# A change to a kernel

A Trainium2 kernel in Tile. Each change is traced through the code before it is run; then its result is given, and at the end why.

## The inputs

From the reference program:

~~~python
D_MODEL = 1024
BATCH = 1
SEQ = 2048
DEPTH = 2
GRID_W = 64
CTX_LEN = 256
HEAD_DIM = 64
A_HEADS = 4
A_KV_HEADS = 2
B_HEADS = 4
B_QK_DIM = HEAD_DIM // 2
C_HEADS = 4
NA_KH = 8
NA_KW = 16
S5_GROUPS = 16
S5_GROUP_CH = 16
S5_STATE = 64
S5_DT_MIN = 1e-3
S5_DT_MAX = 1e-1
A_WIDTH = A_HEADS * HEAD_DIM
A_KV_WIDTH = A_KV_HEADS * HEAD_DIM
B_WIDTH = B_HEADS * HEAD_DIM
C_WIDTH = C_HEADS * HEAD_DIM
S5_WIDTH = S5_GROUPS * S5_GROUP_CH
MIX_WIDTH = A_WIDTH + B_WIDTH + C_WIDTH + S5_WIDTH
IN_SIZES = (A_WIDTH, A_KV_WIDTH, A_KV_WIDTH, A_WIDTH,
            B_WIDTH, B_WIDTH, B_WIDTH, B_WIDTH,
            C_WIDTH, C_WIDTH, C_WIDTH, C_WIDTH,
            S5_WIDTH, S5_WIDTH)
IN_WIDTH = sum(IN_SIZES)
IN_SPLITS = tuple(int(s) for s in np.cumsum(IN_SIZES)[:-1])
Q_BLOCK = 128
ROPE_BASE = 10000.0
RMS_EPS = 1e-6
LN_EPS = 1e-5
DEEPNORM_ALPHA = (2 * DEPTH) ** 0.25
DEEPNORM_BETA = (8 * DEPTH) ** -0.25
kernel_name = "hybrid_parallel_heads_dit_block"
~~~

The reference program's inputs, by name, type and shape:

~~~text
x: float32 [1, 2048, 1024]
c: float32 [1, 1024]
ctx: float32 [1, 256, 1024]
c_ctx: float32 [1024]
w_ada: float32 [2, 1024, 3072]
b_ada: float32 [2, 3072]
w_in: float32 [2, 1024, 3328]
w_out: float32 [2, 1024, 1024]
ln_g: float32 [2, 1024]
ln_b: float32 [2, 1024]
qn_g: float32 [2, 64]
kn_g: float32 [2, 64]
lam_q1: float32 [2, 32]
lam_k1: float32 [2, 32]
lam_q2: float32 [2, 32]
lam_k2: float32 [2, 32]
subln_g: float32 [2, 64]
na_rpb: float32 [2, 4, 15, 31]
s5_a_re: float32 [2, 2, 16, 64]
s5_a_im: float32 [2, 2, 16, 64]
s5_log_dt: float32 [2, 2, 16]
s5_b_re: float32 [2, 2, 16, 64, 16]
s5_b_im: float32 [2, 2, 16, 64, 16]
s5_c_re: float32 [2, 2, 16, 16, 64]
s5_c_im: float32 [2, 2, 16, 16, 64]
s5_d: float32 [2, 256]
w_glu: float32 [2, 256, 512]
~~~

## The kernel

This version passes the check below. Parts that the changes do not touch are left out, as marked.

~~~python
import math
from contextlib import ExitStack, contextmanager
import numpy as np
import concourse.bass as bass
import concourse.tile as tile
from concourse import mybir
F32 = mybir.dt.float32
F32R = mybir.dt.float32r
I32 = mybir.dt.int32
AF = mybir.ActivationFunctionType
OP = mybir.AluOpType
AX = mybir.AxisListType
D = 1024
NK = D // 128
NLAT = 16
NCTX = 2
NT = NLAT + NCTX
DEPTH = 2
KEYS = NT * 128
ALPHA = (2 * DEPTH) ** 0.25
# ... lines 21 to 23 left out
LCH = 16
# ... lines 25 to 28 left out
def ap_of(t, dims, offset=0):
# ... lines 30 to 34 left out
class Beside:
    def __init__(self, prev, per):
        self.prev, self.per, self.sub = prev, per, []
        self.free, self.w, self.mm, self.read, self.keys = False, False, False, False, False
        self.wait, self.end = [None] * 5, [False] * 5
    def step(self, i):
        while not self.end[i]:
            if self.wait[i] is not None:
                if not self.wait[i]():
                    return False
                self.wait[i] = None
            try:
                self.wait[i] = next(self.streams[i])
            except StopIteration:
                self.end[i] = True
                return False
            if self.wait[i] is None:
                return True
        return False
class Fill:
    def __init__(self):
        self.q, self.t, self.light, self.draining, self.merged = [], 0, False, False, False
    def go(self, *streams):
        while self.q and all(self.q[0].end):
            self.q.pop(0)
        return any(s.step(i) for s in self.q[:1 if self.draining else 2] for i in streams)
    def pe(self, n=1):
        for _ in range(n):
            self.go(0)
    def act(self):
        self.go(1, 3)
    def dve(self):
        for s in self.q[:2]:
            while s.sub:
                s.sub.pop(0)()
        self.go(2)
    def keys(self, per=2):
        if self.q and not self.q[0].keys and self.q[0].per <= per:
            self.q[0].step(4)
    def keys_copy(self):
        if self.q and self.q[0].keys:
            self.q[0].step(4)
    def drain(self, s):
        self.draining = True
        while not all(s.end):
# ... lines 80 to 83 left out
            self.keys()
# ... lines 85 to 88 left out
class Net:
    def __init__(self, tc, io, outer):
        self.tc, self.nc, self.io, self.es = tc, tc.nc, io, outer
    def pool(self, es, name, bufs=1, space=None):
        kw = {} if space is None else {"space": space}
        if space is None:
            kw["reuse_waits"] = "tile"
        return es.enter_context(self.tc.tile_pool(name=name, bufs=bufs, **kw))
    def consts(self):
        nc, io = self.nc, self.io
        c = self.c = self.pool(self.es, "consts")
        self.dram = self.pool(self.es, "scratch", space=bass.MemoryType.DRAM)
        self.psum = self.pool(self.es, "psum", space=bass.MemoryType.PSUM)
        jp = c.tile([128, 128], I32, name="jp")
        nc.gpsimd.iota(jp, pattern=[[1, 128]], base=0, channel_multiplier=-1)
        self.ident = c.tile([128, 128], F32, name="ident")
        nc.vector.tensor_scalar(self.ident, jp, 0.0, None, op0=OP.is_equal)
# ... lines 106 to 110 left out
        nc.vector.tensor_add(self.fold, self.ident[:, 0:64], self.ident[:, 64:128])
        self.half = c.tile([128, 64], F32, name="half")
        nc.vector.memset(self.half, 0.5)
        self.two = c.tile([128, 64], F32, name="two")
        nc.vector.memset(self.two, 2.0)
        self.mod = [c.tile([128, 24, 2], F32, name=f"mod{l}") for l in range(DEPTH)]
        self.bT = [c.tile([128, 24], F32, name=f"bT{l}") for l in range(DEPTH)]
        for l in range(DEPTH):
            nc.sync.dma_start(self.bT[l], io["b_ada_t"][l])
        self.coef = [c.tile([128, 2, 2, 16], F32, name=f"coef{l}") for l in range(DEPTH)]
        self.cs = c.tile([128, NK, 2], F32, name="cs")
        cc = c.tile([128, NK, 2], F32, name="cc")
        nc.sync.dma_start(cc, io["cc"])
        th = c.tile([128, NK, 2], F32, name="th")
        nc.scalar.activation(th, cc, AF.Tanh, scale=0.5)
        nc.vector.scalar_tensor_tensor(self.cs, th, 1.0, cc, op0=OP.add, op1=OP.mult)
        nc.vector.tensor_scalar(self.cs, self.cs, 0.5, None, op0=OP.mult)
        dr = self.dram
        self.hT = {(l, t): dr.tile([128, NK, 128], F32, name=f"hT{l}_{t}") for l in range(DEPTH) for t in range(NT)}
        self.x1 = {t: dr.tile([128, D], F32, name=f"x1_{t}") for t in range(NT)}
        self.dg = {t: dr.tile([128, 256], F32, name=f"dg_{t}") for t in range(NT)}
        self.y = {(l, t): dr.tile([128, D], F32, name=f"y{l}_{t}")
                  for l in range(DEPTH) for t in range(NT if l == 0 else NLAT)}
    @contextmanager
    def stage(self):
        with self.tc.tile_pool(name="st", bufs=1, space=bass.MemoryType.PSUM, reuse_waits="tile") as self.st:
            yield
    def ps_s(self, i, cols=512):
        return self.st.tile([128, cols], F32, name=("sx", "sy", "sz")[i])
    def ps_r(self, cols=512):
        return self.st.tile([128, cols], F32, name="s", bufs=3)
    def ps_d(self, cols=512):
        return self.st.tile([128, cols], F32, name="d", bufs=2)
    def ps_tr(self, cols=512):
        return self.psum.tile([128, cols], F32, name="tr")
    def ps_pj(self, cols=512):
# ... lines 147 to 162 stand in the diff
        j = int(t >= NLAT)
        for k in range(NK):
            if k % 2 == 0:
                nc.vector.tensor_scalar(dst[:, k, :], src[k], sc[:, k, j:j + 1], sh[:, k, j:j + 1],
                                        op0=OP.mult, op1=OP.add)
            else:
                nc.scalar.activation(dst[:, k, :], src[k], AF.Identity, bias=sh[:, k, j:j + 1],
                                     scale=sc[:, k, j:j + 1])
    def split(self, h, solo, later=None):
        nc = self.nc
        H = self.hp.tile([128, NK, 128], F32R, name="hH", bufs=2)
        L = self.hp.tile([128, NK, 128], F32R, name="hL", bufs=2)
        nc.scalar.activation(H, h, AF.Copy)
        a = 3 if solo else NK
        nc.gpsimd.tensor_tensor(L[:, :a], h[:, :a], H[:, :a], op=OP.subtract)
        rest = lambda: nc.vector.tensor_tensor(L[:, a:], h[:, a:], H[:, a:], op=OP.subtract)
        if solo:
            later.append(rest) if later is not None else rest()
        return H, L
    def load_w(self, p, src, segs, ncols, width):
        nc = self.nc
        WH, WL = [], []
        for k in range(NK):
            self.split_w(p, self.load_wk(p, src, segs, width, k), ncols, width, k, WH, WL, nc.vector)
        return WH, WL
    def load_wk(self, p, src, segs, width, k, name="wst"):
        st = p.tile([128, width], F32, name=name, bufs=2 if name == "wst" else 1)
        o = 0
        for c0, n in segs:
            self.nc.sync.dma_start(st[:, o:o + n], src[k * 128:(k + 1) * 128, c0:c0 + n])
            o += n
        return st
    def split_w(self, p, st, ncols, width, k, WH, WL, eng):
        nc = self.nc
        wh = p.tile([128, width], F32R, name=f"WH{k}")
        if eng is nc.gpsimd:
            eng.tensor_copy(wh[:, :ncols], st[:, :ncols])
        else:
            nc.scalar.activation(wh[:, :ncols], st[:, :ncols], AF.Copy)
# ... lines 202 to 205 left out
    def mm3(self, ps, H, L, WH, WL, c0, c1):
        for k in range(NK):
            self.mm3k(ps, H, L, WH, WL, c0, c1, k)
    def mm3k(self, ps, H, L, WH, WL, c0, c1, k):
# ... lines 210 to 212 left out
        nc.tensor.matmul(ps, L[:, k, :], WH[k][:, c0:c1], start=False, stop=(k == NK - 1))
# ... lines 214 to 216 left out
    def load_h(self, l, t, first=False):
        h = self.hp.tile([128, NK, 128], F32, name="hT", bufs=2)
        self.nc.sync.dma_start(h, self.io["xT"][t] if first else self.hT[l, t])
        return h
    def sweep(self, l, segs, cols, ctx_cols, epi, first=False, solo=False):
        nc = self.nc
        ncols = sum(n for _, n in segs)
        WH, WL = self.load_w(self.wp, self.io["w_in"][l], segs, ncols, 384)
        self.ps_k = self.ps_pj
        late = ()
        for t, (c0, c1) in self.sweep_tiles(l, cols, ctx_cols):
            h = self.load_h(l, t, first)
            if first:
                self.modulate(l, t, h, [h[:, k, :] for k in range(NK)])
                nc.sync.dma_start(self.hT[l, t], h)
            H, L = self.split(h, solo)
            ps = self.ps_r() if solo else self.ps_pj()
# ... lines 234 to 242 left out
    def sweep_beside(self, prev, F, l, segs, cols, ctx_cols, epi, begin):
        ncols = sum(n for _, n in segs)
        tiles = self.sweep_tiles(l, cols, ctx_cols)
# ... lines 246 to 248 left out
        WH, WL, split, es, at = [], [], {}, {}, {}
        S = Beside(prev, per)
# ... lines 251 to 254 left out
        def pe():
            yield lambda: S.prev is None or S.prev.read
            for n, ts in enumerate(groups):
                c0, c1 = ts[0][1]
                yield lambda: (n < 1 or ("read", n - 1) in at) and n * per in split
                ps = self.ps_pj(ncols * len(ts))
                for i, (t, _) in enumerate(ts):
                    yield lambda: n * per + i in split and not S.sub
                    H, L = split.pop(n * per + i)
                    for k in range(NK):
                        if n == 0 and i == 0:
                            yield weights(k)
                        self.mm3k(ps[:, i * ncols + c0:i * ncols + c1], H, L, WH, WL, c0, c1, k)
                        if k == NK - 1:
                            at["mm", n * per + i] = F.t
                            if i == len(ts) - 1:
                                S.mm = n == N - 1
                                es[n] = epi([t for t, _ in ts], ps)
                        yield None
        def load():
            yield lambda: ("wl", 1) in at and (S.prev is None or S.prev.mm)
            for j in range(len(tiles)):
                yield lambda: j < 2 or ("mm", j - 2) in at
                split[j] = self.split(self.load_h(l, tiles[j][0]), F.light, S.sub)
                yield None
        def act():
            st = {}
            def fetch(k):
                if k < NK:
                    third = k % 3 == 2
                    st[k] = self.load_wk(self.ap if third else self.wp, self.io["w_in"][l], segs, 384, k,
                                         "wst3" if third else "wst")
                    at["w", k] = F.t
            yield lambda: S.prev is None or S.prev.w
            for k in range(3):
                fetch(k)
            yield lambda: S.prev is None or S.prev.mm
            for k in range(NK):
                yield since("w", k)
                self.split_w(self.wp, st.pop(k), ncols, 384, k, WH, WL, self.nc.gpsimd)
                fetch(k + 3)
                S.w = k == NK - 1
                at["wl", k] = F.t
                yield None
            yield lambda: S.free
            begin()
            for n in range(N):
                yield lambda: n in es and (n < 2 or ("ks", n - 2) in at)
                x = None
                while x != "dve":
                    x = next(es[n])
                    if ("read", n) not in at:
                        at["read", n] = F.t
                        S.read = n == N - 1
                    if x == "dve":
                        at["act", n] = F.t
                    yield None
# ... lines 312 to 321 left out
        def keys():
            for n in range(N):
                yield since("ks", n)
                next(es[n])
                S.keys = True
                at["kt", n] = F.t
                yield None
                for _ in es.pop(n):
                    pass
                S.keys = False
                yield None
        S.streams = pe(), act(), dve(), load(), keys()
        return S
    def gate_tanh(self, src, gain=None):
        nc = self.nc
        th = self.ep.tile([128, int(np.prod(src.shape[1:]))], F32, name="gth")
        if len(src.shape) > 2:
            th = th.rearrange("p (t c) -> p t c", t=src.shape[1])
        nc.scalar.activation(th, src, AF.Tanh, scale=0.5)
        if gain is not None:
            if len(src.shape) > 2:
                gain = gain[:, None, :].to_broadcast(list(src.shape))
            nc.gpsimd.tensor_tensor(src, src, gain, op=OP.mult)
        return th
    def gates(self, dst, src, th):
        self.nc.vector.scalar_tensor_tensor(dst, th, 1.0, src, op0=OP.add, op1=OP.mult)
# ... lines 348 to 365 left out
    def proj_a(self, l, kv, run):
        nc, io = self.nc, self.io
        nq = NT if l == 0 else NLAT
        U = dict(col=128 * kv)
        def begin():
            u = self.ua
            U["v"] = u.tile([128, NT, 64], F32, name="a_v")
            U["q"], U["gt"] = (u.tile([128, nq, 128], F32, name=n) for n in ("a_q", "a_gt"))
            U["kst"] = u.tile([128, KEYS], F32R, name="a_kst")
            U["k2"] = k2 = u.tile([128, KEYS], F32R, name="a_k2")
            nc.vector.memset(k2[64:65, :].bitcast(F32), 1.0)
            U["gain"] = gain = self.ep.tile([128, 192], F32, name="gain", bufs=1)
            nc.sync.dma_start(gain, io["qk_gain"][l][None, :].to_broadcast([128, 192]))
        def epi(ts, ps):
            v, q, gt, kst, k2, gain = (U[n] for n in ("v", "q", "gt", "kst", "k2", "gain"))
# ... lines 381 to 387 left out
            nc.scalar.activation(pe[:, c0:c1], ps[:, c0:c1], AF.Copy)
            nc.scalar.activation(v[:, t, :], ps[:, 320:384], AF.Copy)
# ... lines 390 to 402 left out
            if t < NLAT:
                tab = e.tile([128, 2, 64], F32, name="tab")
                nc.sync.dma_start(tab, io["rope_a"][t])
                x = self.rope(None, x, 3, tab, 2, 16)
            if full:
                nc.gpsimd.tensor_tensor(q[:, t, :].rearrange("p (h d) -> p h d", d=64),
                                        x[:, :128].rearrange("p (h d) -> p h d", d=64),
                                        rs[:, :2, None].to_broadcast([128, 2, 64]), op=OP.mult)
            k = e.tile([128, 64], F32, name="kf", bufs=1)
            nc.gpsimd.tensor_tensor(k, x[:, 128:], rs[:, nh - 1:nh].to_broadcast([128, 64]), op=OP.mult)
# ... lines 413 to 419 left out
            tr = self.ps_k(128)
            nc.tensor.transpose(tr, ks.rearrange("p a b -> p (a b)"), self.ident)
            yield
            s = slice(t * 128, (t + 1) * 128)
            nc.scalar.activation(kst[:, s], tr, AF.Copy)
            nc.scalar.activation(k2[0:64, s], tr[0:64], AF.Copy)
        return U, run(l, [(128 * kv, 128), (256 + 64 * kv, 64), (512 + 128 * kv, 128), (384 + 64 * kv, 64)], (0, 384),
                      (128, 384), epi, begin)
    def proj_b(self, l, h, run):
        nc, io = self.nc, self.io
        nq = NT if l == 0 else NLAT
        U = dict(kind="b", maps=2, col=256 + 64 * h, kst=lambda m: U["k"][:, m, :])
        def begin():
            U["k"] = self.ub.tile([128, 2, KEYS], F32R, name="b_kst")
            U["q"] = self.ub.tile([128, nq, 64], F32, name="b_q")
            U["v"], U["gt"] = self.slot(nq)
        def epi(ts, ps):
            v, q, gt, kst = (U[n] for n in ("v", "q", "gt", "k"))
# ... lines 438 to 443 left out
            if full:
                nc.scalar.activation(pe[:, :, :64], ps[:, :, :64], AF.Copy, scale=32 ** -0.5)
            nc.scalar.activation(pe[:, :, 64:c1], ps[:, :, 64:c1], AF.Copy)
            nc.scalar.activation(v[:, t:t + n, :], ps[:, :, 192:256], AF.Copy)
# ... lines 448 to 452 left out
            if t < NLAT:
                tab = e.tile([128, 2, 2, 32], F32, name="tab")[:, :n]
                nc.sync.dma_start(tab, io["rope_b"][t:t + n].rearrange("t p a w -> p t a w"))
# ... lines 456 to 465 left out
            k4 = k.rearrange("p t (h d) -> p (t h) d", d=32)[:, :, None, :].to_broadcast([128, 2 * n, 2, 32])
# ... lines 467 to 470 left out
            tr = self.ps_k(n * 256).rearrange("p (m t c) -> p m t c", m=2, t=n)
            for i in range(n):
                for m in range(2):
                    nc.tensor.transpose(tr[:, m, i], ks[:, i, m], self.ident)
            yield
            nc.scalar.activation(kst[:, :, t * 128:(t + n) * 128], tr.rearrange("p m t c -> p m (t c)"), AF.Copy)
        return U, run(l, [(b0 + 64 * h, 64) for b0 in (768, 1024, 1536, 1280)], (0, 256), (64, 256), epi, begin)
    def proj_c(self, l, h, s, run):
        nc, io = self.nc, self.io
        nq = NT if l == 0 else NLAT
        U = dict(kind="c", maps=1, col=512 + 64 * h, kst=lambda m: U["k"])
        def begin():
            U["v"], U["gt"] = self.slot(nq)
            if s == "a":
                U["k"] = self.uc.tile([128, KEYS], F32R, name="c_kst")
                U["q"] = self.uc.tile([128, nq, 64], F32, name="c_q")
            else:
                U["k"] = self.ub.tile([128, 2, KEYS], F32R, name="b_kst")[:, 0]
                U["q"] = self.ub.tile([128, nq, 64], F32, name="b_q")
            bias = self.uc.tile([128, 25, 64], F32, name="bias" + s)
            U["bias"], U["bin"] = bias, bin_ = bias[:, 0:16], bias[:, 16:25]
            nc.sync.dma_start(bias, io["rpb"][l][:, h])
            cm = self.ep.tile([128, 64], F32, name="cmk", bufs=1)
            nc.sync.dma_start(cm, io["cmask"])
            nc.gpsimd.tensor_tensor(bias, bias, cm[:, None, :].to_broadcast([128, 16, 64]), op=OP.add)
            nc.gpsimd.tensor_copy(bin_, bias[:, 3:12, :])
            nc.gpsimd.memset(bin_[0:64, 8, :], -BIG)
            nc.gpsimd.memset(bin_[64:128, 0, :], -BIG)
        def epi(ts, ps):
            v, q, gt, kst = (U[n] for n in ("v", "q", "gt", "k"))
# ... lines 501 to 506 left out
            if full:
                nc.scalar.activation(q[:, t:t + n, :], ps[:, :, :64], AF.Copy, scale=0.125)
            nc.scalar.activation(pe[:, :, 64:c1], ps[:, :, 64:c1], AF.Copy)
            nc.scalar.activation(v[:, t:t + n, :], ps[:, :, 192:256], AF.Copy)
# ... lines 511 to 521 left out
            tr = self.ps_k(n * 128)
            for i in range(n):
                nc.tensor.transpose(tr[:, i * 128:(i + 1) * 128], ks[:, i].rearrange("p a b -> p (a b)"), self.ident)
            yield
            nc.scalar.activation(kst[:, t * 128:(t + n) * 128], tr, AF.Copy)
        return U, run(l, [(b0 + 64 * h, 64) for b0 in (1792, 2048, 2560, 2304)], (0, 256), (64, 256), epi, begin)
    def attend_a(self, l, G):
# ... lines 529 to 534 left out
        def maxima(b):
# ... lines 536 to 539 left out
            def first(i):
                qv = q[:, ts[i], :].rearrange("p (h d) -> p h d", h=2)
                xh = p.tile([128, 2, 2, 64], F32, name="qn", bufs=4)
                xl = p.tile([128, 2, 65], F32, name="xl")
                nc.gpsimd.tensor_tensor(xh.bitcast(F32R), qv[:, :, None, :].to_broadcast([128, 2, 2, 64]),
                                        self.one[:, :, None, None].to_broadcast([128, 2, 2, 64]), op=OP.mult)
                nc.gpsimd.tensor_tensor(xl[:, :, 0:64], qv, xh[:, :, 0, :], op=OP.subtract)
                tr = self.ps_tr(256)
                for h in range(2):
                    nc.tensor.transpose(tr[:, h * 128:(h + 1) * 128], xh[:, h].rearrange("p a b -> p (a b)"),
                                        self.ident)
                nc.scalar.activation(Q[0][:, :, i * 128:(i + 1) * 128], tr.rearrange("p (h n) -> p h n", h=2), AF.Copy)
                X.append(xl)
            def last(i):
                tr = self.ps_tr(256)
                for h in range(2):
                    nc.tensor.transpose(tr[:65, h * 128:(h + 1) * 128], X[i][:, h, :], self.ident)
                nc.scalar.activation(Q[1][0:65, :, i * 128:(i + 1) * 128], tr[0:65].rearrange("p (h n) -> p h n", h=2),
                                     AF.Copy)
            first(0)
            yield
            for i in range(len(ts)):
                if i + 1 < len(ts):
                    first(i + 1)
                for h in range(2):
# ... lines 565 to 567 left out
                    for j, (k0, wk) in enumerate(runs):
# ... lines 569 to 578 left out
        def finish(ts, acc, ends, w):
            lp = self.ps_tr(w)
            for h in range(2):
                for e, src in enumerate(ends):
                    nc.tensor.matmul(lp[h * 64:(h + 1) * 64, :], self.two, src[:, h, :w], start=(e == 0),
# ... lines 584 to 589 left out
            tr = self.ps_tr(w)
            n = len(ts)
            for i in range(n):
                nc.tensor.transpose(tr[:, i * 128:(i + 1) * 128], yT[:, i * 128:(i + 1) * 128], self.ident)
            yo = p.tile([128, 4, 128], F32, name="PT", bufs=7)
            nc.vector.tensor_tensor(yo[:, :n], tr.rearrange("p (n d) -> p n d", d=128), gt[:, ts[0]:ts[0] + n, :],
                                    op=OP.mult)
            for i, t in enumerate(ts):
                nc.sync.dma_start(self.y[l, t][:, G["col"]:G["col"] + 128], yo[:, i])
        with self.tc.manual_schedule(engines=ORDERED):
            for _ in maxima(0):
                pass
            done = None
            for b, ts in enumerate(blocks):
# ... lines 604 to 606 left out
                Q = Qs.pop(b)
                ahead = maxima(b + 1) if b + 1 < len(blocks) else iter(())
# ... lines 609 to 619 left out
                def value(x):
                    PT = PTs.pop(x)
# ... lines 622 to 632 left out
                for x in range(n):
                    score(x)
                    if x == 1 and done:
                        for _ in done:
                            pass
                        done = None
                    if x:
                        if acc is None:
# ... lines 641 to 648 left out
                if done:
                    for _ in done:
                        pass
                done = finish(ts, acc, sums, w)
                next(done)
            for _ in done:
# ... lines 655 to 667 left out
    def attend(self, l, G, F):
# ... lines 669 to 674 left out
        def prep_q(ts):
            for t in ts:
                x = pre[t] = p.tile([128, 2, 128], F32, name="qn", bufs=4)
                if maps == 1:
                    xv = x.rearrange("p r (s d) -> p r s d", s=2)
                    src = G["q"][:, t, None, :].to_broadcast([128, 2, 64])
                    hi, lo = xv[:, 0], xv[:, 1]
                    one = self.one[:, :, None].to_broadcast([128, 2, 64])
                else:
                    xv = x.rearrange("p m (r s d) -> p m r s d", r=2, s=2)
                    src = G["q"][:, t, :].rearrange("p (m d) -> p m d", m=2)[:, :, None, :].to_broadcast([128, 2, 2, 32])
                    hi, lo = xv[:, :, :, 0, :], xv[:, :, :, 1, :]
                    one = self.one[:, :, None, None].to_broadcast([128, 2, 2, 32])
                nc.gpsimd.tensor_tensor(hi.bitcast(F32R), src, one, op=OP.mult)
                nc.gpsimd.tensor_tensor(lo, src, hi, op=OP.subtract)
        def prep(ts):
            tr = self.ps_tr(256 * len(ts))
            q2 = p.tile([128, 2, 2, 128], F32R, name="qs")
            for i, t in enumerate(ts):
                x = pre.pop(t)
                for m in range(2):
                    nc.tensor.transpose(tr[:, (i * 2 + m) * 128:(i * 2 + m + 1) * 128], x[:, m, :], self.ident)
                qs[t] = q2[:, i]
            nc.scalar.activation(q2[:, :len(ts)].rearrange("p a m n -> p (a m n)"), tr, AF.Copy)
        def scores(t, m, part=None):
# ... lines 700 to 702 left out
            for j, (s, c, o0, k0, w) in enumerate(r["mm"]):
                if part in (None, c):
                    for x, lt in enumerate(r["ops"]):
                        nc.tensor.matmul(s[:, o0:o0 + w], lt, r["ks"][:, k0:k0 + w], start=(x == 0),
                                         stop=(x == len(r["ops"]) - 1))
        def begin(t, m):
# ... lines 709 to 716 left out
            else:
# ... lines 718 to 722 left out
                for j, w in enumerate((1024, 512, 768) if ncol > 1024 else (ncol,)):
# ... lines 724 to 726 left out
            for k0, w in runs:
                c = next(j for j, x in enumerate(tiles) if x[1] <= o < x[2])
# ... lines 729 to 732 left out
        def maxes(t, m):
            r = R[t, m]
            tiles, ncol, sm = r.pop("tiles"), r["ncol"], r["sm"]
            mx, nm = sm[:, 0:5], sm[:, 5:6]
            if kind == "c" and t < NLAT:
# ... lines 738 to 740 left out
                bias = G["bin"] if 2 <= t <= 13 else G["bias"][:, {0: 7, 1: 5, 14: 3, 15: 1}[t]:][:, :8, :]
                nc.vector.tensor_tensor_reduce(sb[:, :nw], s[:, :nw], bias.rearrange("p a b -> p (a b)"), scale=1.0,
# ... lines 743 to 745 left out
            else:
                for j, (s, _, _) in enumerate(tiles):
# ... lines 748 to 756 left out
        def exp(t, m, j):
            r = R[t, m]
            if j < r["n"]:
                src, a, b = r["exps"][j]
                nc.scalar.activation(r["P"](a, b), src, AF.Exp, bias=r["sm"][:, 5:6], accum_out=r["sm"][:, 6 + j:7 + j])
# ... lines 762 to 786 left out
        def trans(t, g):
# ... lines 788 to 791 left out
            tr = r["tr", g] = self.ps_tr() if maps == 2 or g == 0 or t == steps[-1] else self.ps_s(2)
            for j, (kt, c, w) in enumerate(grp):
                nc.tensor.transpose(tr[:w, j * 128:(j + 1) * 128], r["P"](c, c + w), self.ident)
        def evac(t, g):
# ... lines 796 to 800 left out
            tr = r.pop(("tr", g))
# ... lines 802 to 805 left out
            for w, x, y in spans:
                nc.scalar.activation(PT[:w, x:y], tr[:w, x * 128:y * 128].rearrange("p (a b) -> p a b", b=128), AF.Copy)
        def pv(t, g):
# ... lines 809 to 813 left out
            PT = R[t, 0].pop(("PT", g))
            for j, (kt, c, w) in enumerate(grp):
# ... lines 816 to 819 left out
        def ycopy(t):
            ys = R[t, 0]["ys"] = p.tile([128, 128], F32, name="ys")
            nc.scalar.activation(ys, acc.pop(t), AF.Copy)
# ... lines 823 to 826 left out
        def norm(t):
            r = R[t, 0]
            yy = p.tile([128, 64], F32, name="yy")
            nc.scalar.activation(yy, r["y"], AF.Copy, scale=r["sm"][:, 12:13])
# ... lines 831 to 836 left out
        def finish(t):
            r = R.pop((t, 0))
            R.pop((t, 1), None)
# ... lines 840 to 861 left out
        for i in range(n + (3 if maps == 2 else 2)):
            if maps == 2:
# ... lines 864 to 924 left out
                if i % 2:
                    F.keys()
# ... lines 927 to 932 left out
                if i % 2 == 0:
                    F.keys(1)
# ... lines 935 to 939 left out
            else:
# ... lines 941 to 975 left out
                F.keys()
# ... lines 977 to 982 left out
    def b_consts(self, l):
        nc, io = self.nc, self.io
# ... lines 985 to 987 left out
        nc.sync.dma_start(lv, io["lam"][l][None].to_broadcast([128, 4, 32]))
# ... lines 989 to 998 left out
        nc.sync.dma_start(self.sub, io["subln"][l][None, :].to_broadcast([128, 64]))
        nc.vector.tensor_scalar(self.sub, self.sub, 0.5 * (1.0 - lam_init), None, op0=OP.mult)
    def s5_prep(self, l):
        nc, io, dr = self.nc, self.io, self.dram
# ... lines 1003 to 1008 left out
        with ExitStack() as es:
# ... lines 1010 to 1015 left out
            nc.sync.dma_start(a, io["s5_a"][l])
            ldt = T()
            nc.sync.dma_start(ldt, io["s5_dt"][l])
            b = T((128, 2, 16, 16))
            nc.sync.dma_start(b, io["s5_b"][l])
            c = T((128, 2, 16, 16))
            nc.sync.dma_start(c, io["s5_c"][l])
            dsk = T((16, 16))
            nc.sync.dma_start(dsk, io["s5_dT"][l])
# ... lines 1025 to 1030 left out
            def horner(r, cs):
                q = T()
                v.tensor_scalar(q, r, cs[-1], None, op0=OP.mult)
                for ck in reversed(cs[:-1]):
# ... lines 1035 to 1054 left out
            def sincos(x):
                n = rnd(x, 1.0 / (2.0 * math.pi))
                c1 = 6.28125
                c2 = float(np.float32(round((2 * math.pi - c1) * 2 ** 22) / 2 ** 22))
                c3 = 2 * math.pi - c1 - c2
                r = T()
                v.scalar_tensor_tensor(r, n, -c1, x, op0=OP.mult, op1=OP.add)
                v.scalar_tensor_tensor(r, n, -c2, r, op0=OP.mult, op1=OP.add)
                v.scalar_tensor_tensor(r, n, -c3, r, op0=OP.mult, op1=OP.add)
# ... lines 1064 to 1115 left out
            bc = lambda x: x[:, :, None].to_broadcast([128, 16, 16])
            cmul(bb[:, 0], bb[:, 1], bc(rr), bc(ri), b[:, 0], b[:, 1], (128, 16, 16))
            for m in (1, 2, 4, 8):
                n = m
                o = [pw[:, i, m + 1:2 * m + 1] for i in range(2)]
                f = lambda i: pw[:, i, m:m + 1].to_broadcast([128, n, 16])
# ... lines 1122 to 1135 left out
            v.tensor_tensor(di, self.ident[:16, None, :16].to_broadcast([16, 16, 16]),
                            dsk[:, :, None].to_broadcast([16, 16, 16]), op=OP.mult)
            cni = T((128, 16, 16))
            v.tensor_scalar(cni, c[:, 1], -1.0, None, op0=OP.mult)
            for g in range(NG):
                E = p.tile([128, 2, 16, 16], F32, name="E", bufs=2)
                Fm = p.tile([128, 2, 16, 16], F32, name="Fm", bufs=2)
                for dst, tab, x, neg in ((E, pwa, bb, False), (Fm, pwc, c, True)):
                    w = [tab[:, i, :, g, None].to_broadcast([128, 16, 16]) for i in range(2)]
                    y = [x[:, i, g, None, :].to_broadcast([128, 16, 16]) for i in range(2)]
# ... lines 1146 to 1156 left out
                tr = self.ps_d()
                for hf in range(2):
                    for i in range(2):
                        o = (hf * 2 + i) * 128
                        nc.tensor.transpose(tr[:, o:o + 128], E[:, i, hf * 8:(hf + 1) * 8, :], self.ident)
                bm = p.tile([128, 2, 2, 128], F32, name="bm", bufs=2)
                nc.scalar.activation(bm.rearrange("p a b n -> p (a b n)"), tr, AF.Copy)
# ... lines 1164 to 1175 left out
                nc.scalar.activation(kf[:, 256:496], kp[0][:16, 0:240], AF.Copy)
                nc.scalar.activation(kf[:, 0:240], kp[1][:16, 0:240], AF.Copy)
# ... lines 1178 to 1182 left out
    def proj_d(self, l):
# ... lines 1184 to 1186 left out
        def epi(ts, ps):
            t, = ts
            u = self.ep.tile([128, 256], F32, name="ks")
            nc.scalar.activation(u, ps[:, :256], AF.Copy)
            yield "pe"
            tr = self.ps_k(256)
            for i in range(2):
                nc.tensor.transpose(tr[:, i * 128:(i + 1) * 128], u[:, i * 128:(i + 1) * 128], self.ident)
            c0 = CCH + 8 * t if t < NLAT else 8 * (t - NLAT)
            for i in range(2):
                src = ap_of(tr, [[-1, LCH], [LCH, 8]], offset=i * 128 + LCH - 1)
                nc.vector.tensor_copy(uT[i][:, :, c0:c0 + 8], src)
# ... lines 1199 to 1212 left out
    def scan(self, l, p, B):
# ... lines 1214 to 1224 left out
        while m < SEG:
            f = [pw[:, i, m:m + 1].to_broadcast([128, m, 16]) for i in range(2)]
            a = [pw[:, i, 1:m + 1] for i in range(2)]
            t = [flat[:, i * 128:i * 128 + m * 16].rearrange("p (k g) -> p k g", g=16) for i in range(4)]
            for i, (x, y) in enumerate(((0, 0), (1, 1), (0, 1), (1, 0))):
# ... lines 1230 to 1250 left out
        for k in range(SEG):
            Xn, t, s = tiles(NS, k)
            step(X, Xn, t, s, cf, seg(k), NS)
            nc.scalar.activation(seg(k), X[:, 0:2], AF.Copy)
# ... lines 1255 to 1259 left out
        v.tensor_copy(ce[:, 0], pw[:, 0:1, SEG].to_broadcast([128, 2, 16]))
# ... lines 1261 to 1264 left out
        for g in range(NS):
            nc.scalar.activation(C[:, :, g], X[:, 0:2, 0], AF.Copy)
# ... lines 1267 to 1271 left out
        for g in range(1, NS, n):
            bc = lambda x: ap_of(pw, [[0, n], [16, SEG], [1, 16]], offset=x * (SEG + 1) * 16)
            cc = lambda x: ap_of(C, [[16, n], [0, SEG], [1, 16]], offset=(x * NS + g) * 16)
            for q, (x, y, op) in enumerate((((0, 0), (1, 1), OP.subtract), ((0, 1), (1, 0), OP.add))):
# ... lines 1276 to 1282 left out
    def group_d(self, l):
        nc, io, dr = self.nc, self.io, self.dram
# ... lines 1285 to 1288 left out
        with ExitStack() as es:
            p = self.pool(es, "sp", bufs=2)
            B = p.tile([128, NCH, 2, 16], F32, name="big0", bufs=1)
            def load_u(g):
                u = p.tile([128, 2, NCH], F32, name="U")
                nc.sync.dma_start(u, ud[g].rearrange("(h s) c n -> (s c) h n", h=2))
                return u
            for g in range(NG):
# ... lines 1297 to 1306 left out
                for i in range(2):
                    nc.scalar.activation(B[0:64, :, i, g], ps[0:64, i * NCH:(i + 1) * NCH], AF.Copy)
# ... lines 1309 to 1315 left out
            for q in range(2):
                nc.scalar.activation(Xn[0:64, q], B[0:64, :, q, :].rearrange("p n g -> p g n"), AF.Copy)
# ... lines 1318 to 1345 left out
            for g in range(NG):
                i, j = divmod(g, 8)
                src = gd[g].rearrange("h (t c) n -> c h t n", c=16)
                nc.sync.dma_start(GT[j * 16:(j + 1) * 16, i].rearrange("p (h t) n -> p h t n", h=2), src)
            GS = p.tile([128, 2, NCH, LCH], F32, name="big1", bufs=1)
            nc.scalar.activation(GS[:, 0], GT[:, 0].rearrange("p t c -> p c t"), AF.Copy)
            v.tensor_copy(GS[:, 1], GT[:, 1].rearrange("p t c -> p c t"))
            wg = p.tile([128, 2, 512], F32, name="wg", bufs=1)
            nc.sync.dma_start(wg, io["w_glu"][l].rearrange("(i p) n -> p i n", p=128))
            v.tensor_scalar(wg, wg, 0.125, None, op0=OP.mult)
            for t in range(nq):
                c0 = CCH + 8 * t if t < NLAT else 8 * (t - NLAT)
                gs = p.tile([128, 256], F32, name="U")
# ... lines 1359 to 1368 left out
    def out_proj(self, l):
        nc, io = self.nc, self.io
        with ExitStack() as es:
# ... lines 1372 to 1375 left out
            nc.sync.dma_start(lg, io["ln_g"][l][None, :].to_broadcast([128, D]))
            lb = wp.tile([128, D], F32, name="lb")
            nc.sync.dma_start(lb, io["ln_b"][l][None, :].to_broadcast([128, D]))
            gate = {}
            for j in range(2 if l == 0 else 1):
                gate[j] = wp.tile([128, D], F32, name=f"gate{j}")
                for a in range(2):
                    ps = self.ps_r()
                    for k in range(4):
                        g = self.mod[l][:, 16 + a * 4 + k, j:j + 1]
                        nc.tensor.matmul(ps[:, k * 128:(k + 1) * 128], g.to_broadcast([128, 128]), self.ident,
                                         start=True, stop=True)
                    nc.scalar.activation(gate[j][:, a * 512:(a + 1) * 512], ps, AF.Copy)
            WH, WL = self.load_w(wp, io["w_out"][l], [(0, D)], D, D)
            if l + 1 < DEPTH:
                self.s5_prep(l + 1)
            late = None
            for n, t in enumerate(tiles):
# ... lines 1394 to 1396 left out
                nc.sync.dma_start(xin, io["xn"][t * 128:(t + 1) * 128, :] if l == 0 else self.x1[t])
                H = p.tile([128, NK, 128], F32R, name="yH")
                L = p.tile([128, NK, 128], F32R, name="yL")
                for a in range(2):
                    tr = self.ps_tr()
                    for k in range(4):
                        nc.tensor.transpose(tr[:, k * 128:(k + 1) * 128], yin[:, (a * 4 + k) * 128:(a * 4 + k + 1) * 128],
                                            self.ident)
                    hv = H[:, a * 4:a * 4 + 4].rearrange("p k n -> p (k n)")
                    nc.scalar.activation(hv, tr, AF.Copy)
                    nc.vector.tensor_sub(L[:, a * 4:a * 4 + 4].rearrange("p k n -> p (k n)"), tr, hv)
# ... lines 1408 to 1427 left out
                nc.scalar.activation(zn, z, AF.Identity, bias=mv[:, 3:4], scale=mv[:, 2:3])
                nc.gpsimd.tensor_tensor(zn, zn, lg, op=OP.mult)
                nc.vector.tensor_add(zn, zn, lb)
                if l == DEPTH - 1:
                    nc.sync.dma_start(io["out"][t * 128:(t + 1) * 128, :], zn)
                    continue
                nc.sync.dma_start(self.x1[t], zn)
                def late(t=t, zn=zn):
                    hT = p.tile([128, NK, 128], F32, name="hn")
                    src = []
                    for a in range(2):
                        tr = self.ps_pj() if a else self.ps_acc()
                        for k in range(4):
                            nc.tensor.transpose(tr[:, k * 128:(k + 1) * 128],
                                                zn[:, (a * 4 + k) * 128:(a * 4 + k + 1) * 128], self.ident)
                        src += [tr[:, k * 128:(k + 1) * 128] for k in range(4)]
                    self.modulate(l + 1, t, hT, src)
                    nc.sync.dma_start(self.hT[l + 1, t], hT)
            if late:
                late()
    def chain(self, l, units):
        F = Fill()
        old, S = None, None
        with self.stage():
            self.ps_k = self.ps_tr
            with self.tc.manual_schedule(engines=ORDERED | {mybir.EngineType.PE}):
                for i, (G, beside) in enumerate(units):
                    if S is not None:
                        F.drain(S)
                    g = self.attend(l, G(), F)
                    next(g)
                    S = None
                    if beside:
# ... lines 1461 to 1463 left out
                        S = nxt
                        S.free = True
                    if i + 1 < len(units) and units[i + 1][1]:
                        nxt = units[i + 1][1](F, S)
                        F.q.append(nxt)
                    F.merged = True
                    while old is not None:
                        if next(old, None) is None:
# ... lines 1472 to 1475 left out
                    while next(g):
                        pass
                    old = g
                for _ in old:
                    pass
                if S is not None:
                    F.drain(S)
    def run(self):
        self.consts()
        self.binm, self.coutm, self.t0 = {}, {}, {}
        for l in range(DEPTH):
            with ExitStack() as es:
                self.wp = self.pool(es, "wp")
                self.hp = self.pool(es, "hp")
                self.ep = self.pool(es, "ep", bufs=2)
                self.ub = self.pool(es, "ub")
                self.vg = [(self.ub, "0")]
                U = {}
                self.b_consts(l)
                def auto(solo):
                    def run(l, segs, cols, ctx_cols, epi, begin):
                        begin()
                        self.sweep(l, segs, cols, ctx_cols, epi, solo=solo)
                    return run
                def beside(F, prev):
                    return lambda *a: self.sweep_beside(prev, F, *a)
                def proj(u, run, slot="a"):
                    f = {"a": self.proj_a, "b": self.proj_b, "c": self.proj_c}[u[0]]
                    U[u], r = f(l, int(u[1]), slot, run) if u[0] == "c" else f(l, int(u[1]), run)
                    return r
                unit = lambda u, nxt=None, slot="a": (
                    lambda: U[u], (lambda F, prev: proj(nxt, beside(F, prev), slot)) if nxt else None)
                with ExitStack() as es2:
                    self.ua = self.pool(es2, "ua")
# ... lines 1510 to 1516 stand in the diff
                        next(d)
                        self.proj_dg(l)
                        next(d, None)
                        proj("a0", auto(True))
                    self.ap = self.pool(es2, "ap", bufs=2)
                    with self.stage():
                        self.attend_a(l, U["a0"])
                    self.ps_k = self.ps_pj
                    proj("b0", auto(False))
                    self.chain(l, [unit("b0", "a1")])
                    with self.stage():
                        self.attend_a(l, U["a1"])
                    self.ps_k = self.ps_pj
                    proj("b1", auto(False))
                with ExitStack() as es2:
# ... lines 1532 to 1542 stand in the diff
    with ExitStack() as es:
        net = Net(tc, io, es)
        net.run()
def _rope_tables():
    def table(half):
        inv = np.float32(10000.0) ** (-np.arange(half, dtype=np.float32) / np.float32(half))
        tok = np.arange(NLAT * 128)
        out = []
        for pos in (tok // 64, tok % 64):
            ang = pos.astype(np.float32)[:, None] * inv.astype(np.float32)
            out.append((np.cos(ang), np.sin(ang)))
        cos = np.concatenate([np.concatenate([c, c], 1) for c, _ in out], 1)
        sin = np.concatenate([np.concatenate([-s, s], 1) for _, s in out], 1)
        tab = np.stack([cos, sin], 1).astype(np.float32)
        return np.ascontiguousarray(tab.reshape(NLAT, 128, 2, 4 * half))
    return table(16), table(8)
def _arrange(inputs):
    x = {k: np.asarray(v) for k, v in inputs.items()}
    xn = np.ascontiguousarray(np.concatenate([x["x"][0], x["ctx"][0]], 0))
    a = {"xn": xn, "xT": np.ascontiguousarray(xn.reshape(NT, 128, NK, 128).transpose(0, 3, 2, 1))}
    cc = np.stack([x["c"][0], x["c_ctx"]], 1)
    a["cc"] = np.ascontiguousarray(cc.reshape(NK, 128, 2).transpose(1, 0, 2))
    for n in ("w_ada", "w_in", "w_out", "w_glu", "ln_g", "ln_b"):
        a[n] = np.ascontiguousarray(x[n])
    a["b_ada_t"] = np.ascontiguousarray(x["b_ada"].reshape(DEPTH, 24, 128).transpose(0, 2, 1))
    a["qk_gain"] = np.ascontiguousarray(np.concatenate([np.tile(x["qn_g"], (1, 2)), x["kn_g"]], 1))
    a["lam"] = np.ascontiguousarray(np.stack([x["lam_q1"], x["lam_k1"], x["lam_q2"], x["lam_k2"]], 1))
    a["subln"] = np.ascontiguousarray(x["subln_g"])
    a["rope_a"], a["rope_b"] = _rope_tables()
    w = np.arange(64)
    col = np.clip(w[None, :] - w[:, None] + 15, 0, 30)
    row = np.clip(np.arange(16)[None, :] - np.arange(2)[:, None], 0, 14)
    rpb = x["na_rpb"][:, :, row][:, :, :, :, col]
    a["rpb"] = np.ascontiguousarray(rpb.transpose(0, 2, 4, 1, 3, 5).reshape(DEPTH, 128, 4, 16, 64))
    cs = np.clip(w - 8, 0, 48)
    ok = (w[None, :] >= cs[:, None]) & (w[None, :] < cs[:, None] + 16)
    a["cmask"] = np.ascontiguousarray(np.tile(np.where(ok, 0.0, -BIG).astype(np.float32), (2, 1)))
    ab = np.stack([x["s5_a_re"], x["s5_a_im"]], 1)
    a["s5_a"] = np.ascontiguousarray(ab.transpose(0, 2, 4, 1, 3).reshape(DEPTH, 128, 2, 16))
    a["s5_dt"] = np.ascontiguousarray(np.repeat(x["s5_log_dt"], 64, axis=1).reshape(DEPTH, 128, 16))
    b = np.stack([x["s5_b_re"], x["s5_b_im"]], 1)
    a["s5_b"] = np.ascontiguousarray(b.transpose(0, 2, 4, 1, 3, 5).reshape(DEPTH, 128, 2, 16, 16))
    c = np.stack([x["s5_c_re"], x["s5_c_im"]], 1)
    a["s5_c"] = np.ascontiguousarray(c.transpose(0, 2, 5, 1, 3, 4).reshape(DEPTH, 128, 2, 16, 16))
    a["s5_dT"] = np.ascontiguousarray(x["s5_d"].reshape(DEPTH, 16, 16).transpose(0, 2, 1))
    return a
def kernel(**inputs):
# ... lines 1590 to 1593 left out
    io = {k[3:]: nc.dram_tensor(k, v.shape, mybir.dt.from_np(v.dtype), kind="ExternalInput").ap()
          for k, v in arrays.items()}
    io["out"] = nc.dram_tensor("out_0", (NLAT * 128, D), F32, kind="ExternalOutput").ap()
    with tile.TileContext(nc, **TCKW) as tc:
        hybrid_kernel(tc, io)
    r = run_bass_kernel_spmd(nc, [arrays], core_ids=[0])
    return r.results[0]["out_0"].reshape(1, NLAT * 128, D)
~~~

## The check

Each version is built for the chip and then run in the instruction-level simulator with its race detector on. The run must end, and the outputs must be finite and agree with the reference within bounds. A version can fail by a data race, a semaphore race, a deadlock, NaN or inf, wrong values, a read of memory that it has not written, or a refusal by the build. The simulator fills memory that was never written with NaN and refuses most reads of bytes that still belong to an earlier tile. Tile gives a tile its slot at its first write; tiles of one tag take their slots in the order in which the code first writes them, while other ready work may be reordered; a deadlock over slots is found when the kernel is built.

## Change 1, to the kernel above

~~~diff
--- before.py
+++ after.py
@@ -147,16 +147,74 @@
         return self.psum.tile([128, cols], F32, name="pj")
     def ps_acc(self, cols=512):
         return self.st.tile([128, cols], F32, name="acc")
-    def ada(self, l, n0, n1, p, bufs):
-        nc, io = self.nc, self.io
-        for n in range(n0, n1):
-            w = p.tile([128, NK, 128], F32, name="hT", bufs=bufs)
-            nc.sync.dma_start(w, io["w_ada"][l].rearrange("(k p) n -> p k n", p=128)[:, :, n * 128:(n + 1) * 128])
-            ps = self.ps_pj(2)
-            for k in range(NK):
-                nc.tensor.matmul(ps, w[:, k, :], self.cs[:, k, :], start=(k == 0), stop=(k == NK - 1))
-            nc.vector.tensor_scalar(self.mod[l][:, n, :], ps, self.bT[l][:, n:n + 1], float(8 <= n < 16), op0=OP.add,
-                                    op1=OP.add)
+    def ada_w(self, l, c, j, p, bufs):
+        w = p.tile([128, 2, 512], F32, name="hT", bufs=bufs)
+        src = self.io["w_ada"][l].rearrange("(k p) n -> p k n", p=128)
+        self.nc.sync.dma_start(w, src[:, 2 * j:2 * j + 2, c * 512:(c + 1) * 512])
+        return w
+    def ada_mm(self, ps, w, k):
+        self.nc.tensor.matmul(ps, self.cs[:, k, :], w[:, k % 2, :], start=(k == 0), stop=(k == NK - 1))
+    def ada_row(self, ps, row):
+        self.nc.scalar.activation(row, ps, AF.Copy)
+        return row
+    def ada_tr(self, row):
+        tr = self.ps_tr(8)
+        for i in range(4):
+            self.nc.tensor.transpose(tr[:, 2 * i:2 * i + 2], row[:, i * 128:(i + 1) * 128], self.ident[:2, :2])
+        return tr
+    def ada_out(self, l, c, tr):
+        bias = self.bT[l][:, c * 4:c * 4 + 4, None].to_broadcast([128, 4, 2])
+        self.nc.vector.scalar_tensor_tensor(self.mod[l][:, c * 4:c * 4 + 4, :], tr.rearrange("p (n j) -> p n j", j=2),
+                                            float(2 <= c < 4), bias, op0=OP.add, op1=OP.add)
+    def ada(self, l, p):
+        for c in range(4):
+            ps = self.ps_pj()[:2]
+            for j in range(4):
+                w = self.ada_w(l, c, j, p, 3)
+                for k in (2 * j, 2 * j + 1):
+                    self.ada_mm(ps, w, k)
+            self.ada_out(l, c, self.ada_tr(self.ada_row(ps, p.tile([2, 512], F32, name="row", bufs=2))))
+    def ada_beside(self, prev, F, chunks):
+        S = Beside(prev, 1)
+        ws, pss, rows, done = {}, {}, {}, set()
+        jobs = [(c, j) for c in range(len(chunks)) for j in range(4)]
+        def fetch(i):
+            if i < len(jobs):
+                c, j = jobs[i]
+                ws[i] = self.ada_w(*chunks[c], j, self.hp, 2)
+        def pe():
+            yield lambda: S.prev is None or S.prev.read
+            fetch(0)
+            fetch(1)
+            for i, (c, j) in enumerate(jobs):
+                if j == 0:
+                    yield lambda: c < 1 or c - 1 in rows
+                    ps = self.ps_pj()[:2]
+                w = ws.pop(i)
+                for k in (2 * j, 2 * j + 1):
+                    self.ada_mm(ps, w, k)
+                    if k == NK - 1:
+                        pss[c] = ps
+                    if k % 2:
+                        fetch(i + 2)
+                    yield None
+        def act():
+            for c in range(len(chunks)):
+                yield lambda: c in pss and (c < 2 or c - 2 in done)
+                rows[c] = self.ada_row(pss.pop(c), self.ap.tile([2, 512], F32, name="wst3", bufs=1))
+                yield None
+        def keys():
+            for c, (l, n) in enumerate(chunks):
+                yield lambda: c in rows
+                tr = self.ada_tr(rows[c])
+                S.keys = True
+                yield None
+                self.ada_out(l, n, tr)
+                S.keys = False
+                done.add(c)
+                yield None
+        S.streams = pe(), act(), iter(()), iter(()), keys()
+        return S
     def modulate(self, l, t, dst, src):
         nc = self.nc
         sh, sc = self.mod[l][:, 0:8], self.mod[l][:, 8:16]
@@ -1510,7 +1568,7 @@
                     with self.stage():
                         if l == 0:
                             with ExitStack() as es1:
-                                self.ada(0, 0, 16, self.pool(es1, "ad"), 3)
+                                self.ada(0, self.pool(es1, "ad"))
                                 self.s5_prep(0)
                         self.proj_d(l)
                         d = self.group_d(l)
@@ -1532,11 +1590,10 @@
                     self.uc = self.pool(es2, "uc")
                     self.vg = [(self.uc, "1"), (self.uc, "2"), (self.ub, "0")]
                     self.ap = self.pool(es2, "ap", bufs=2)
+                    chunks = [(l, 4), (l, 5)] + [(l + 1, c) for c in range(4) if l + 1 < DEPTH]
                     self.chain(l, [unit("b1", "c0"), unit("c0", "b2"), unit("b2", "c1"), unit("c1", "b3"),
-                                   unit("b3", "c2"), unit("c2", "c3", "b"), unit("c3")])
-                    self.ada(l, 16, 24, self.hp, 2)
-                    if l + 1 < DEPTH:
-                        self.ada(l + 1, 0, 16, self.hp, 2)
+                                   unit("b3", "c2"), unit("c2", "c3", "b"),
+                                   (lambda: U["c3"], lambda F, prev: self.ada_beside(prev, F, chunks))])
             with self.stage():
                 self.out_proj(l)
 def hybrid_kernel(tc, io):
~~~

### Trace

1. The diff, hunk by hunk.
- Hunk 1 replaces `ada` with `ada_w`, `ada_mm`, `ada_row`, `ada_tr`, `ada_out`, a new `ada` and `ada_beside`. It touches SBUF tags "hT" (pools "ad", "hp"), "row" ("ad") and "wst3" ("ap"), PSUM tags "pj" and "tr", and `cs`, `ident`, `bT`, `mod`.
- Hunk 2 calls `ada(0, pool)` for chunks 0 to 3 of layer 0.
- Hunk 3 drops the two `ada` calls after the chain and gives unit "c3" a beside job: 6 chunks at l=0, 2 at l=1.

2. Arithmetic. `ada_mm` has `cs[:, k, :]` [128,2] stationary and `w[:, k % 2, :]` [128,512] moving. The output is `ps_pj()[:2]`, [2,512] fp32, one bank. With j=0..3, k covers 0..7, `start` at k=0 and `stop` at k=7. `src[:, 2j:2j+2, ...]` puts row block k at index k%2. Chunk c covers columns 512c to 512c+511, that is n=4c..4c+3. Chunk 5 ends at column 3072 = 24·128, in bounds. `float(2 <= c < 4)` is n=8..15, matching the old `8 <= n < 16`.

3. Transposes. The input `row[:, i*128:(i+1)*128]` is [2,128], the identity is `ident[:2, :2]`, and the output is `tr[:, 2i:2i+2]`, [128,2] fp32, 8-byte aligned. So tr[p, 2i+j] = row[j, 128i+p], which `"p (n j) -> p n j"` maps to `mod[p, 4c+i, j]`. The Trainium skill, "PSUM — Partial Sum Buffer", states that several transposes packed in one bank are fine when nothing accumulates. All 8 columns are written before the read. `ada_out` has one PSUM tensor input (`tr`) and one SBUF input (broadcast `bT`), which is legal for VectorE. `ada_row` is a ScalarE copy from PSUM on partitions 0 and 1, both written by the matmuls.

4. First-stage `ada`. "hT" has 3 slots for 16 tiles, each read by two matmuls, with automatic scheduling. "pj" is freed by `ada_row`, "tr" by `ada_out`. Each wait points to an instruction traced earlier, so no cycle forms. Space: the "hT" tile is 2·512·4 = 4096 B, equal to the old 8·128·4. "row" adds 2·2048 = 4096 B in "ad"; the total cannot be formed from the printed lines.

5. "wst3" in pool "ap". `load_wk` makes it [128,384], 1536 B, `bufs=1`. The new tile is 2048 B with the same `bufs`, so the slot grows by 512 B. In the second `es2`, `self.ap` is set before the chain, and the tag is already used there by `sweep_beside`. Its last earlier reader is `split_w` of c3's projection, which is drained before attend "c3".

6. Does the beside job start too early? At unit i=5 the lines `nxt = units[i + 1][1](F, S)` and `F.q.append(nxt)` queue the ada job with prev = c3's projection. `pe()` waits on `S.prev.read`, set when the last projection group's "pj" tile has had its first `act` step. The projection's own groups reuse "pj" on the same `("read", n - 1)` condition, and that step covers the ScalarE copies out of `ps` up to the first yield in `epi`. By then all projection matmuls and all `load_h` calls are traced, so "hT" slots wait only on earlier `split` work. `S.sub` closures read `h` later on VectorE, but `pe` of the projection requires `not S.sub` before its matmuls, so they are traced as well.

7. "hT" ring, 2 slots. `fetch(0)` and `fetch(1)` fill both. Job 0 runs k=0 and k=1, then `fetch(2)`, traced after both readers of w0. Job 7 (c=1, j=3) fetches job 9 after k=7. The last fetches fall out at `i < len(jobs)`. From `fetch(2)` on, every DMA's slot waits only on matmuls traced before it.

8. "pj" ring, 1 slot. Chunk c's first matmul waits for `c - 1 in rows`, so the ScalarE copy of chunk c−1 is already traced. `rows` is never popped, so the condition stays true. The lambdas read `c` while the generator is suspended at that value, which is the intended one.

9. "wst3" ring, 1 slot. `act()` waits on `c in pss and (c < 2 or c - 2 in done)`, a gate fit for two slots. Can row c be traced before `ada_tr(rows[c-1])`? If so, ScalarE's write of row c waits for PE's transposes of row c−1. Those are traced later on an ordered PE, and they need the "tr" slot. A cycle closes only if something ahead of them needs ScalarE work traced after row c. Attend's `trans`/`evac` pairs on "tr", and its scores waiting on `exp`, are such work. So the trace order decides this step.

10. Order during unit 5. `keys()` steps only `self.q[0]`, and q[0] is the projection until it ends and `go` pops it. `go` steps `q[:2]`, so ada's `pe` and `act` may advance after `prev.read`. Row 1 needs 16 `pe` steps plus two `act` steps while the projection's last `keys` steps remain. The projection ends a few steps after its last read, and `drain` limits `go` to `q[:1]`. How much of attend "c2" remains then depends on left-out lines. After the pop, ada is q[0] and `keys` serves it.

11. Order during unit 6. `per` = 1 passes both `F.keys()` and `F.keys(1)`. The "c" branch prints one `F.keys()` at line 976, so about one transpose slot per iteration. Row c needs 8 more `pe` steps after row c−1, then an `act` step. A `keys` call in that interval traces `ada_tr(rows[c-1])` first, if the rows before it are already transposed. The counts of `F.pe` and `F.act` per iteration are left out (lines 941 to 975), so the overtaking is not shown by printed lines. A projection tile needs 8 `pe` steps and one keys pair per tile or pair of tiles, which is the same order of rate as a chunk here. In `drain`, `self.keys()` appears in each loop trip; the rest of that loop is left out. There ada has no attend work between, so a late transpose only delays row c: chunk c+1's matmuls need `c in rows`, and they would have to be traced before `ada_tr(c-1)` to block, which a `keys` call per trip prevents.

12. "tr" sharing. `keys()` sets `S.keys = True` after `ada_tr`, and `keys_copy` then traces `ada_out`, the same two-step protocol as the projection's `keys`. The release now comes from VectorE rather than ScalarE. `ada_out` depends only on the transposes and `bT`, so it cannot wait on later work.

13. Readers of `mod`. `out_proj(l)` reads `mod[l][:, 16:24]` (chunks 4, 5), and its `late` calls `modulate(l + 1)`, which reads columns 0:16 (chunks 0 to 3 of l+1). The final `F.drain(S)` ends all ada streams inside `chain`, before `out_proj`. The two empty iterators end at their first step. No explicit waits went with the removed block.

14. Weighing. Values, operands and bounds check out, and no fault is certain. The riskiest access is the single-slot "wst3" write behind a two-deep gate, which could give a slot deadlock at build. It is held off by `yield lambda: c < 1 or c - 1 in rows`, which puts 8 matmul steps between rows, together with the per-iteration `F.keys()`. Space growth ranks second. The forecast is a pass, with deadlock the main alternative.

Verdict before the run: it passes the check (chance of passing: 62 in 100).

### Result

The version deadlocked.

~~~text
DeadlockException: Deadlock detected!
Tile qn_27893 (needed by I-27894, InstTensorTensor from kernel.py::746) is waiting for a slot of tag 'qn' (without tag= or offset=, a tile's tag is its name) of pool 'ap' (bufs=4); all of that tag's slots are held by qn_27521, qn_27524, qn_27880, qn_27883.
Tile wst3_27601 (needed by I-27602, InstActivation from kernel.py::158) is waiting for a slot of tag 'wst3' (without tag= or offset=, a tile's tag is its name) of pool 'ap' (bufs=1); all of that tag's slots are held by wst3_27534.
Tile hT_27609 (needed by I-27610, InstDMACopy from kernel.py::153) is waiting for a slot of tag 'hT' (without tag= or offset=, a tile's tag is its name) of pool 'hp' (bufs=2); all of that tag's slots are held by hT_27585, hT_27596.
Tile pj_27603 (needed by I-27604, InstMatmult from kernel.py::156) is waiting for a slot of tag 'pj' (without tag= or offset=, a tile's tag is its name) of pool 'psum' (bufs=1); all of that tag's slots are held by pj_27557.
If the tiles on a line above must be live at the same time, raise bufs= for their tag or give some of them another tag.
  line 1654, in kernel: with tile.TileContext(nc, **TCKW) as tc:
~~~

## Trying a fix

Step 9 has the fault. wst3_27601, wanted by `ada_row`'s I-27602, finds its one slot held by wst3_27534; pj_27603 waits behind it, held by pj_27557. Row c must follow the transposes of row c-1, so `act()` needs the previous chunk in `done`.

~~~diff
--- before.py
+++ after.py
@@ -201,5 +201,5 @@
         def act():
             for c in range(len(chunks)):
-                yield lambda: c in pss and (c < 2 or c - 2 in done)
+                yield lambda: c in pss and (c < 1 or c - 1 in done)
                 rows[c] = self.ada_row(pss.pop(c), self.ap.tile([2, 512], F32, name="wst3", bufs=1))
                 yield None
~~~

Each row copy is now traced after the previous row's transposes and `ada_out`, so the single slot waits only on earlier work, and the next matmuls on "pj" follow the copy. No space is added. The new risk is a later ada job: more of it may fall to `drain`, whose left-out lines must alternate both `keys` steps. The run may also show a fault in values or space that the deadlock hid. A pass is likely. Chance of passing: 83 in 100.

The patched version passed the check.

The run confirms that the gate with `c - 1 in done` removes the deadlock; the patched version was not run on a chip. The patch cures the fault for the check and keeps the beside job. `done` is set after `ada_out`, one `keys` step later than the slot needs. This only moves the row's copy to a later place in the trace; the copy has no dependency on the previous chunk's `ada_out`. The last `drain` is not where the row's copy was traced: the message also names `qn_27893`, a later tile of `attend`, and that `drain` comes after all attend work of the chain.

## Why change 1 failed

The deciding rule comes from the code: a tag with `bufs=1` lets a new tile be written only after the last read of the previous one, so that read must not stand behind work that waits for the new tile. A gate that looks back one chunk, to a reader already traced, secures this. Testing `rows` shows only a traced write, and it admits the matmul that blocks the ordered PE. Before the change, `fetch(k + 3)` was traced after `split_w` had read the slot.

On a chip. The build stops while the instructions are being ordered, so no program exists and nothing reaches a chip.

The trace in hindsight. Step 9 found the mismatch ("a gate fit for two slots") but named attend's work as what closes a cycle. Its condition that a cycle closes only through "ScalarE work traced after row c" is false: the next chunk's first matmul waits for row c's own copy to free `pj`. That short cycle appears in step 11, where it is limited to `drain` and dismissed with "which a `keys` call per trip prevents".

Step 10 held the fact that allows the overtaking but did not carry it to the cycle: `keys()` steps only `self.q[0]`, while `go` steps `q[:2]`. For c=0 and c=1, `c < 2` asks nothing of `done`, so both rows and chunk 2's first matmul can be traced while the projection is still q[0] and ada's `keys` stream is unserved. Which chunk failed is not named; likely an early one.

Step 11 leaned on a `keys` call between rows, from rates it could not count. Step 14 is false in saying that `c < 1 or c - 1 in rows` holds the fault off: it tests that the row was written, not read. The patched version passes with that line unchanged and the gate in `act()` tightened.

To carry over. When a change adds interleaved generator streams under a manual schedule, check that the readers of the tile whose slot is reused cannot stand behind work that waits for the new tile. A gate that looks back no more than `bufs` tiles of that tag, and tests that their readers are already traced, is a sure way to get this. A gate deeper than `bufs` is not surely closed by the relative rates of the streams, least of all when the reader's stream is stepped only for the head of the queue.
